# A change to a kernel

A Trainium2 kernel in raw Bass. Each change is traced through the code before it is run; then its result is given, and at the end why.

## The inputs

From the reference program:

~~~python
D_MODEL = 1024
BATCH = 1
SEQ = 512
DEPTH = 1
RET_HEADS = 4
RET_DK = 128
RET_DV = 256
RET_CHUNK = 128
DIFF_HEADS = 4
DIFF_DK = 128
DIFF_DV = 256
Q_BLOCK = 128
ROPE_THETA = 10000.0
N_GROUPS = 4
EXPERTS_PER_GROUP = 8
N_EXPERTS = 32
TOP_K = 2
D_EXPERT = 512
MOE_BLOCK = 128
EPS = 1e-6
RET_QK = 512
RET_V = 1024
DIFF_QK = 1024
DIFF_V = 1024
IN_OFFSETS = (512, 1024, 2048, 3072, 4096, 5120, 6144, 7168)
D_IN = 8192
CHUNK = 64
D_MIX = D_MODEL
ATTN_HEADS = 8
ATTN_KV_HEADS = 2
HEAD_DIM = 64
ATTN_GROUP = ATTN_HEADS // ATTN_KV_HEADS
WINDOW = 128
WIN_CHUNKS = WINDOW // CHUNK
BAND = (WIN_CHUNKS + 1) * CHUNK
D_ATTN = ATTN_HEADS * HEAD_DIM
D_KV = ATTN_KV_HEADS * HEAD_DIM
POOL_WINDOWS = (2, 4, 8, 16)
POOL_GROUPS = len(POOL_WINDOWS)
D_POOL = D_MIX - D_ATTN
POOL_GROUP_DIM = D_POOL // POOL_GROUPS
D_IN_2 = D_ATTN + 2 * D_KV + D_POOL
REL_BUCKETS = 32
REL_MAX_DIST = 128
PEER_KEYS = 128
PEER_EXPERTS = PEER_KEYS * PEER_KEYS
PEER_HEADS = 8
PEER_TOPK = 16
def setup_inputs(seed=0):
    out = dict(first_inputs(seed))
    for name, value in second_inputs(seed + 1).items():
        if name != "x":
            out[name + "_2"] = value
    return out
def setup_inputs(seed=0):
    import zlib
    import numpy as np
    out = dict(_drawn_inputs(seed))
    spreads = {}
    factors = {'lam_q1': 3.571,
     'lam_k1': 4.196,
     'lam_q2': 3.612,
     'lam_k2': 2.946,
     'diff_norm': 4.716,
     'b_router_group': 16.313,
     'b_router_expert': 4.253,
     'norm_final': 2.711,
     'norm1_g_2': 4.753,
     'q_norm_g_2': 8.0,
     'k_norm_g_2': 8.0,
     'attn_sinks_2': 8.0,
     'pool_scale_2': 14.675,
     'norm2_g_2': 64.0,
     'rel_bias_2': 4.399}
    for name, (base, spread) in spreads.items():
        noise = np.random.default_rng([zlib.crc32(name.encode()), seed]).standard_normal(out[name].shape)
        drawn = base * np.exp(spread * noise) if base else spread * noise
        out[name] = __import__('jax').numpy.asarray(drawn.astype(out[name].dtype))
    for name, factor in factors.items():
        out[name] = (out[name] * factor).astype(out[name].dtype)
    return out
~~~

## The kernel

This version passes the check below. Parts that the changes do not touch are left out, as marked.

~~~python
from contextlib import ExitStack
import concourse.bass as bass
from concourse import mybir
F32 = mybir.dt.float32
F32R = mybir.dt.float32r
I32 = mybir.dt.int32
U32 = mybir.dt.uint32
ACT = mybir.ActivationFunctionType
ALU = mybir.AluOpType
AX = mybir.AxisListType
P = 128
T = 512
TT = T // P
D = 1024
DC = D // P
HEADS = 4
DV = 256
EPS = 1e-6
LAMBDA_INIT = 0.2
ATT_SCALE = float(P) ** -0.5
SLAB = 4096
EXPERTS = 32
# ... lines 23 to 28 left out
HD = 64
# ... lines 30 to 40 left out
S_MOE = 22
S_IN2 = S_MOE + 3 * EXPERTS
# ... lines 43 to 51 left out
        self.sem, self.n = sem, 0
# ... lines 53 to 81 left out
def load_halves(m, sp, first, until):
    def one(s, half):
# ... lines 84 to 96 left out
def act_high(m, act, s, j, slot):
    first_block = isinstance(s, int) and s < S_MOE
    if j % 2 == 0:
        act.wait_ge(m.half_loaded[j // 2], s * 16 + (16 if first_block else 16 * (S_MOE + 2 - S_IN2)))
    if first_block:
        if s >= 1:
            act.wait_ge(m.products, 4 * s + j - 3)
    elif j == 0 and (not isinstance(s, int) or s >= S_IN2 + 2):
        act.wait_ge(m.products, 4 * s - 4)
    w = SLAB // 4
    act.activation(m.high[:, slot, j * w:(j + 1) * w], m.half_slab[:, j // 2, (j % 2) * w:(j % 2 + 1) * w],
                   ACT.Copy).then_inc(m.highs, 1)
def pool_low(m, pool, s, slot):
    w = SLAB // 4
    for j in range(4):
        pool.wait_ge(m.highs, split_number(s) + (j + 1))
        pool.tensor_tensor(m.low[:, slot, j * w:(j + 1) * w], m.half_slab[:, j // 2, (j % 2) * w:(j % 2 + 1) * w],
                           m.high[:, slot, j * w:(j + 1) * w].bitcast(F32), ALU.subtract).then_inc(m.lows, 1)
def split_ahead(m, nc, block, first, last):
    @block.sync
    def _(sp):
        load_halves(m, sp, first + 2, min(last + 3, S_MOE))
    @block.gpsimd
    def _(pool):
        for s in range(first + 1, min(last + 2, S_MOE)):
            pool_low(m, pool, s, 0)
# ... lines 123 to 126 left out
def pe_features(m, pe, s, acts, tiles=4):
    slot = s % m.split_slots
    for j in range(tiles):
        pe.wait_ge(m.lows, split_number(s) + j + 1)
        m.wait_bank(pe, s, j)
        for k in range(DC):
            at = slice((j * DC + k) * P, (j * DC + k + 1) * P)
# ... lines 134 to 136 left out
def pe_tokens(m, pe, s, acts):
    slot = s % m.split_slots
    for q in range(4):
        pe.wait_ge(m.lows, split_number(s) + q + 1)
        for j in range(TT):
            if q == 0:
                m.wait_bank(pe, s, j)
            for k in (2 * q, 2 * q + 1):
                tok, at = slice(j * P, (j + 1) * P), slice(k * 512, (k + 1) * 512)
# ... lines 146 to 148 left out
def split_acts(m, act, dve, source, high, low, counts, ahead=0):
# ... lines 150 to 155 left out
def stage_linear_split(nc, m, name, jobs, source=None):
    m.begin(jobs[0][0])
    with ExitStack() as own:
        acts_high, acts_low = m.sem(name + "_high"), m.sem(name + "_low")
        block = own.enter_context(nc.Block(no_gpsimd_drain=True))
        first, last = jobs[0][0], jobs[-1][0]
        @block.sync
        def _(sp):
            for s in range(first + 2, min(last + 3, S_WQ)):
                load_halves(m, sp, s, s + 1)
        @block.gpsimd
        def _(pool):
            for s in range(first + 1, min(last + 2, S_WQ)):
                pool_low(m, pool, s, s % 2)
        @block.tensor
        def _(pe):
            if source is not None:
                pe.wait_ge(acts_low, DC)
            for s, acts, _, _, _ in jobs:
                pe_features(m, pe, s, acts)
        @block.scalar
        def _(act):
            if source is not None:
                for k in range(DC):
                    act.activation(jobs[0][1][0][:, k, :], source[:, k, :], ACT.Copy).then_inc(acts_high, 1)
            for s in range(first, min(last + 1, S_WQ - 1)):
                for j in range(4):
                    act_high(m, act, s + 1, j, (s + 1) % 2)
        @block.vector
        def _(dve):
            chain = lambda instruction: m.chain(dve, instruction)
            if source is not None:
                high, low = jobs[0][1]
# ... lines 189 to 201 left out
def stage_modulation(nc, m):
    with ExitStack() as own:
        sb = lambda name, shape, dt=F32: own.enter_context(nc.sbuf_tensor(name, shape, dt))
# ... lines 205 to 211 left out
        turn = sb("turn", [P, T])
# ... lines 213 to 233 left out
        block = own.enter_context(nc.Block(no_gpsimd_drain=True))
# ... lines 235 to 242 left out
        def _(sp):
            for s in range(4):
                if s >= 3:
                    sp.wait_ge(m.ada_used, s - 2)
                sp.dma_start(ada[:, s % 3, :], d.w_ada[s]).then_inc(ada_loaded[s % 3], 16)
            sp.dma_start(m.xT[:, :, :], d.x).then_inc(xin, 16)
            sp.wait_ge(xin, 16)
# ... lines 250 to 271 left out
        def _(pe):
            pe.wait_ge(wide_ready, 1)
            pe.wait_ge(small, 16 * len(loads))
            for h in range(SWA_HEADS):
                if h >= 4:
                    pe.wait_ge(dist_sb, h - 3)
                pe.matmul(m.bank[h % 4][:, 0:VEC], rel_wide[:, h, :], buckets[:, :],
                          start=True, stop=True).then_inc(dist_mm, 1)
# ... lines 280 to 318 left out
    chain = lambda instruction: m.chain(dve, instruction)
# ... lines 320 to 322 left out
def stage_norm(nc, m, name, src, dst, scale, shift=None, work=None, prefetch=False):
    work = dst if work is None else work
    squares, total, root, scaled = m.norm_sems
    n = m.norms
    m.norms += 1
    with ExitStack() as own:
        rstd = own.enter_context(nc.sbuf_tensor(name + "_rstd", [P, T], F32))
        block = own.enter_context(nc.Block(no_gpsimd_drain=True))
        @block.sync
        def _(sp):
            if prefetch:
                load_first_expert(m, sp)
        @block.scalar
        def _(act):
            for k in range(DC):
                act.activation(work[:, k, :], src[:, k, :], ACT.Square).then_inc(squares, 1)
            act.wait_ge(total, n + 1)
            act.activation(rstd[:, :], m.bank[4][:, :], ACT.Sqrt, bias=m.eps[:, :], scale=1.0 / D).then_inc(root, 1)
            if shift is not None:
                for k in range(DC):
                    act.wait_ge(scaled, n * DC + k + 1)
                    act.activation(dst[:, k, :], dst[:, k, :], ACT.Identity, bias=shift[:, k:k + 1])
        @block.tensor
        def _(pe):
            for k in range(DC):
                pe.wait_ge(squares, n * DC + k + 1)
                mm = pe.matmul(m.bank[4][:, :], m.ones, work[:, k, :], start=(k == 0), stop=(k == DC - 1))
            mm.then_inc(total, 1)
        @block.vector
        def _(dve):
            dve.wait_ge(root, n + 1)
            m.chain(dve, dve.reciprocal(rstd[:, :], rstd[:, :]))
            for k in range(DC):
                dve.scalar_tensor_tensor(out=dst[:, k, :], in0=src[:, k, :], scalar=scale[:, k:k + 1],
                                         in1=rstd[:, :], op0=ALU.mult, op1=ALU.mult).then_inc(scaled, 1)
def stage_norm_split(nc, m, name, src, dst, scale, shift=None, first=None):
    squares, total, root, scaled = m.norm_sems
    n = m.norms
    m.norms += 1
    high, low = dst
    with ExitStack() as own:
        rstd = own.enter_context(nc.sbuf_tensor(name + "_rstd", [P, T], F32))
        work = own.enter_context(nc.sbuf_tensor(name + "_work", [P, DC, T], F32))
        rounded = m.sem(name + "_rounded")
        block = own.enter_context(nc.Block(no_gpsimd_drain=True))
        @block.sync
        def _(sp):
            if first is not None:
                load_halves(m, sp, first, first + 2)
        @block.gpsimd
        def _(pool):
            if first is not None:
                pool_low(m, pool, first, 0)
# ... lines 376 to 392 left out
        def _(pe):
            for k in range(DC):
                pe.wait_ge(squares, n * DC + k + 1)
                mm = pe.matmul(m.bank[4][:, :], m.ones, work[:, k, :], start=(k == 0), stop=(k == DC - 1))
            mm.then_inc(total, 1)
        @block.vector
        def _(dve):
            dve.wait_ge(root, n + 1)
            m.chain(dve, dve.reciprocal(rstd[:, :], rstd[:, :]))
            for k in range(DC):
                dve.scalar_tensor_tensor(out=work[:, k, :], in0=src[:, k, :], scalar=scale[:, k:k + 1],
                                         in1=rstd[:, :], op0=ALU.mult, op1=ALU.mult).then_inc(scaled, 1)
            for k in range(DC):
                dve.wait_ge(rounded, k + 1)
                if shift is None:
                    dve.tensor_tensor(low[:, k, :], work[:, k, :], high[:, k, :].bitcast(F32), ALU.subtract)
                else:
                    dve.scalar_tensor_tensor(out=low[:, k, :], in0=work[:, k, :], scalar=shift[:, k:k + 1],
                                             in1=high[:, k, :].bitcast(F32), op0=ALU.add, op1=ALU.subtract)
# ... lines 412 to 416 left out
        block = own.enter_context(nc.Block(no_gpsimd_drain=True))
# ... lines 418 to 420 left out
        def _(pe):
            for s, _, _ in rotated:
                pe_features(m, pe, s, acts)
            for s, _ in values:
                pe_tokens(m, pe, s, acts)
        @block.vector
        def _(dve):
            chain = lambda instruction: m.chain(dve, instruction)
            for s, dst, chunk in rotated:
                for j in range(4):
                    m.wait_product(dve, s, j)
                    acc = m.bank[j]
                    dve.tensor_tensor(straight[:, :], acc[:, :], m.rot_cos[:, :], ALU.mult)
                    dve.tensor_tensor(crossed[0:half, :], acc[half:P, :], m.rot_sin[half:P, :], ALU.mult)
                    chain(dve.tensor_tensor(crossed[half:P, :], acc[0:half, :], m.rot_sin[0:half, :], ALU.mult))
                    chain(dve.tensor_tensor(dst[:, chunk + j, :], straight[:, :], crossed[:, :], ALU.add))
                    dve.sem_inc(m.emptied, 1)
        @block.scalar
        def _(act):
            for s, _, _ in rotated:
                for j in range(4):
                    act_high(m, act, s + 1, j, 0)
            m.wait_emptied(act, 4 * len(rotated))
            for s, column in values:
                for j in range(4):
                    act_high(m, act, s + 1, j, 0)
                m.wait_product(act, s, 3)
                for j in range(TT):
                    act.activation(vals[:, j, column:column + 512], m.bank[j][:, :], ACT.Copy).then_inc(m.emptied, 1)
# ... lines 450 to 460 left out
def stage_retention(nc, m, qT, kT, vals, roT):
    with ExitStack() as own:
        sb = lambda name, shape: own.enter_context(nc.sbuf_tensor(name, shape, F32))
        decay = sb("decay", [P, HEADS, T])
        probs = sb("ret_probs", [P, 2, TT, T])
        squares = sb("ret_sq", [P, 2, T])
        std = sb("ret_std", [P, T])
        s = Names()
        s.decay, s.scores, s.weighted, s.out_ready, s.squares, s.total, s.root, s.normed = (
            m.sem(f"ret_{x}") for x in ("decay", "scores", "weighted", "out", "squares", "total", "root", "normed"))
        block = own.enter_context(nc.Block(no_gpsimd_drain=True))
# ... lines 472 to 475 left out
        def _(sp):
            sp.dma_start(decay[:, :, :], m.dram.decay).then_inc(s.decay, 16)
            sp.wait_ge(s.decay, 16)
# ... lines 479 to 505 left out
        def _(act):
            for h in range(HEADS):
                head_norm_act(m, act, o_banks[h % 2], ss_bank, squares, std, h, s)
        @block.vector
        def _(dve):
            chain = lambda instruction: m.chain(dve, instruction)
            dve.wait_ge(s.decay, 16)
            def weigh(h):
                if h >= 2:
                    dve.wait_ge(s.out_ready, h - 1)
                for j in range(TT):
                    dve.wait_ge(s.scores, TT * h + (1 if j == 0 else TT))
                    dve.tensor_tensor(probs[:, h % 2, j, j * P:T], score[j],
                                      decay[:, h, 0:T - j * P], ALU.mult).then_inc(s.weighted, 1)
            weigh(0)
            for h in range(HEADS):
                if h + 1 < HEADS:
                    weigh(h + 1)
                dve.wait_ge(s.root, h + 1)
                chain(dve.reciprocal(std[:, :], std[:, :]))
                for c in range(2):
                    last = dve.tensor_tensor(roT[:, 2 * h + c, :], o_banks[h % 2][c][:, :], std[:, :], ALU.mult)
                last.then_inc(s.normed, 1)
def stage_linear(nc, m, name, jobs, source=None, modulates=False):
    m.begin(jobs[0][0])
    gates = {"times_silu": ACT.Silu, "sigmoid": ACT.Sigmoid}
    with ExitStack() as own:
# ... lines 533 to 536 left out
        block = own.enter_context(nc.Block(no_gpsimd_drain=True))
        tiles = [(job, j) for job in jobs for j in range(4)]
        h0 = m.act_splits
        first, last = jobs[0][0], jobs[-1][0]
# ... lines 541 to 561 left out
        def _(pool):
            for s in range(first + 1, min(last + 2, S_MOE)):
                pool_low(m, pool, s, 0)
        @block.tensor
        def _(pe):
            for s, acts, needed, _, _, _ in jobs:
                if needed:
                    pe.wait_ge(low_count, h0 + needed)
                pe_features(m, pe, s, acts)
# ... lines 571 to 592 left out
        def _(dve):
# ... lines 594 to 598 left out
            for (s, _, _, kind, ops, into), j in tiles:
                dst, at = ops[0], ops[1] + j
# ... lines 601 to 643 left out
def stage_diff(nc, m, qT, kT, vals, doT):
    units = [(h, t) for h in range(HEADS) for t in range(TT)]
    with ExitStack() as own:
        sb = lambda name, shape: own.enter_context(nc.sbuf_tensor(name, shape, F32))
# ... lines 648 to 650 left out
        squares = sb("diff_sq", [P, 2, T])
# ... lines 652 to 656 left out
        block = own.enter_context(nc.Block(no_gpsimd_drain=True))
# ... lines 658 to 661 left out
        def _(pe):
# ... lines 663 to 670 left out
            def turn(u):
                h, t = units[u]
                pe.wait_ge(s.mixed, u + 1)
                if u >= 1:
                    pe.wait_ge(s.turned_sb, u)
                for j in range(t + 1):
                    mm = pe.transpose(t_bank[:, j * P:(j + 1) * P], p[:, u % 2, 0, j * P:(j + 1) * P], m.ident)
                mm.then_inc(s.turned, 1)
# ... lines 679 to 744 left out
        def _(dve):
            chain = lambda instruction: m.chain(dve, instruction)
            def normed(h):
                dve.wait_ge(s.root, h + 1)
                chain(dve.reciprocal(std[:, :], std[:, :]))
                for c in range(2):
                    last = dve.scalar_tensor_tensor(out=doT[:, 2 * h + c, :], in0=o_bank[c][:, :],
# ... lines 752 to 769 left out
            for u, (h, t) in enumerate(units):
# ... lines 771 to 775 left out
                mixed = p[:, u % 2, 0, 0:w]
# ... lines 777 to 783 left out
def stage_route(nc, m, hT):
    E = EXPERTS
    with ExitStack() as own:
        sb = lambda name, shape, dt=F32: own.enter_context(nc.sbuf_tensor("rt_" + name, shape, dt))
# ... lines 788 to 811 left out
        one = sb("one", [P, 2, TT])
# ... lines 813 to 818 left out
        rows = sb("rows", [P, 2, D])
# ... lines 820 to 822 left out
        turned, rows_ready = m.sem("rt_turned"), m.sem("rt_rows")
        rows_out = [m.sem(f"rt_rows_out{i}") for i in range(2)]
        block = own.enter_context(nc.Block(no_gpsimd_drain=True))
# ... lines 826 to 828 left out
        def _(sp):
            sp.dma_start(w_r[:, :, :], d.w_router).then_inc(loads, 16)
            sp.dma_start(b_r[:, :], d.b_router.to_broadcast([P, 36])).then_inc(loads, 16)
            for t in range(TT):
                sp.wait_ge(rows_ready, 2 * (t + 1))
                sp.dma_start(d.h_rows[t * P:(t + 1) * P, :], rows[:, t % 2, :]).then_inc(rows_out[t % 2], 16)
            for i in range(2):
                sp.wait_ge(rows_out[i], 16 * TT // 2)
# ... lines 837 to 861 left out
        def _(act):
            for t in range(TT):
                if t >= 2:
                    act.wait_ge(rows_out[t % 2], 16 * (t // 2))
                for i in range(2):
                    act.wait_ge(turned, 2 * t + i + 1)
                    act.activation(rows[:, t % 2, i * 512:(i + 1) * 512], m.bank[4 + i][:, :], ACT.Copy).then_inc(rows_ready, 1)
            act.wait_ge(gx_ready, 1)
            act.activation(gexp[:, :, :], gexp[:, :, :], ACT.Exp).then_inc(gx_done, 1)
            act.activation(m.pair_w[:, 1, :], m.pair_w[:, 1, :], ACT.Exp).then_inc(gx_done, 1)
        @block.vector
        def _(dve):
# ... lines 874 to 890 left out
            for t in range(TT):
                last = dve.tensor_tensor(e_in[:, t, :].rearrange("p (g e) -> p g e", g=GROUPS),
# ... lines 893 to 902 left out
            for k in range(2):
                last = dve.tensor_tensor(hot[:, k, :, :], bcast(iota[:, 0:E], 1, TT), bcast(picked[:, k, :], 2, E), ALU.is_equal)
# ... lines 905 to 959 left out
            dve.sem_inc(dest_ready, 1)
        @block.gpsimd
        def _(pool):
            pool.wait_ge(dest_ready, 1)
            pool.dma_start(d.slot_token.rearrange("(p b) o -> p (b o)", b=BLOCKS), zeros[:, :]).then_inc(zeroed, 16)
            pool.wait_ge(zeroed, 16)
            pool.wait_ge(dest_ready, 2)
            for k in range(2):
                for t in range(TT):
                    pool.indirect_dma_start(
                        out=d.slot_token, out_offset=bass.IndirectOffsetOnAxis(ap=dest_t[:, k, t:t + 1], axis=0),
                        in_=ids[:, k, t:t + 1], in_offset=None).then_inc(scattered, 16)
            pool.wait_ge(scattered, 16 * 2 * TT)
            pool.dma_start(m.pairs[:, :], d.slot_token.rearrange("(p b) o -> p (b o)", b=BLOCKS)).then_inc(table, 16)
            pool.wait_ge(table, 16)
def stage_experts(nc, m):
    F = 512
# ... lines 977 to 979 left out
    with ExitStack() as own:
        sb = lambda name, shape, dt=F32: own.enter_context(nc.sbuf_tensor("moe_" + name, shape, dt))
# ... lines 982 to 995 left out
        block = own.enter_context(nc.Block(no_gpsimd_drain=True))
# ... lines 997 to 1016 left out
        def _(sp):
            for p in range(2, COUNT):
                for h in range(2):
                    if p >= 3:
                        sp.wait_ge(m.lows, slabs_before(p - 3) + 2 * h + 2)
                    sp.dma_start(raw(p, h), m.weights[slab_at[p]][:, h * half:(h + 1) * half]).then_inc(m.moe_loaded[p % 3][h], 16)
            e = sp.value_load(m.steer[0:1, 0:1], min_val=0, max_val=EXPERTS - 1)
            for i in range(2):
                sp.wait_ge(m.lows, slabs_before(COUNT + i - 3) + 4)
                sp.dma_start(m.over_w[i], m.weights[bass.ds(e * 3 + (S_MOE + i), 1)].rearrange("a p n -> (a p) n")
                             ).then_inc(m.over_gu[0], 16)
# ... lines 1028 to 1054 left out
        def _(pe):
# ... lines 1056 to 1069 left out
            def into_hidden(i, p, bank, h):
                pe.wait_ge(m.lows, slabs_before(p) + 2 * h + 2)
                for k in range(4 * h, 4 * h + 4):
                    at, cols = slice(k * P, (k + 1) * P), slice(k * F, (k + 1) * F)
# ... lines 1074 to 1088 left out
            def down(i):
# ... lines 1090 to 1093 left out
                for k in range(4):
                    if k % 2 == 0:
                        pe.wait_ge(m.lows, slabs_before(p) + k + 2)
                    for n in range(2):
                        at, cols = slice(k * P, (k + 1) * P), slice(k * D + n * F, k * D + (n + 1) * F)
# ... lines 1099 to 1116 left out
        def _(act):
            def highs(p):
                if p >= 2:
                    act.wait_ge(m.products, slabs_before(p - 1))
                for h in range(2):
                    wait_raw(act, p, h)
                    act.activation(m.high[:, p % 2, h * half:(h + 1) * half], raw(p, h), ACT.Copy).then_inc(m.highs, 2)
            def turned(i):
                for n in range(2):
# ... lines 1126 to 1128 left out
                    act.activation(x_high[:, i % 2, n * F:(n + 1) * F], m.bank[4 + n][:, :], ACT.Copy).then_inc(xt_high, 1)
# ... lines 1130 to 1134 left out
            def hidden(i):
# ... lines 1136 to 1138 left out
                act.activation(hid_high[:, :], m.bank[6][:, :], ACT.Copy).then_inc(hidt_high, 1)
            def out(i):
# ... lines 1141 to 1143 left out
                for n in range(2):
                    act.activation(y[:, i % 2, n * F:(n + 1) * F], m.bank[2 + n][:, :], ACT.Copy).then_inc(y_sb, 1)
# ... lines 1146 to 1164 left out
        def _(dve):
            def low(p, h):
                part = slice(h * half, (h + 1) * half)
                dve.wait_ge(m.highs, slabs_before(p) + 2 * h + 2)
                dve.tensor_tensor(m.low[:, p % 2, part], raw(p, h), m.high[:, p % 2, part].bitcast(F32),
                                  ALU.subtract).then_inc(m.lows, 2)
            def turned(i):
                for n in range(2):
                    part = slice(n * F, (n + 1) * F)
                    dve.wait_ge(xt_high, 2 * i + n + 1)
                    dve.tensor_tensor(x_low[:, i % 2, part], m.bank[4 + n][:, :], x_high[:, i % 2, part].bitcast(F32),
                                      ALU.subtract).then_inc(xt_low, 1)
# ... lines 1177 to 1182 left out
            def hidden_low(i):
                dve.wait_ge(hidt_high, i + 1)
                dve.tensor_tensor(hid_low[:, :], m.bank[6][:, :], hid_high[:, :].bitcast(F32), ALU.subtract).then_inc(hidt_low, 1)
            chain = lambda instruction: m.chain(dve, instruction)
            dve.memset(x[:, :, :], 0.0)
            dve.memset(m.over_x[:, :, :], 0.0)
            chain(dve.tensor_copy(pair_f[:, :], m.pairs[:, :]))
            chain(dve.tensor_scalar(second_f[:, :], pair_f[:, :], float(T), float(T), ALU.is_ge, ALU.mult))
            chain(dve.tensor_tensor(m.tokens[:, :], pair_f[:, :], second_f[:, :], ALU.subtract))
            dve.sem_inc(named, 1)
            turned(0)
            low(0, 0)
            low(0, 1)
            turned(1)
            low(1, 0)
            low(1, 1)
            for i in range(E):
                if i + 1 < E:
                    low(at_gate(i + 1), 0)
                    low(at_gate(i + 1), 1)
                hidden(i)
                low(at_down(i), 0)
                hidden_low(i)
                low(at_down(i), 1)
                if i + 1 < E:
                    low(at_up(i + 1), 0)
# ... lines 1209 to 1258 stand in the diff
        sb = lambda name, shape: own.enter_context(nc.sbuf_tensor("in2_" + name, shape, F32))
        squares = sb("sq", [P, 2, T])
        std = sb("std", [P, 2, T])
        run = sb("run", [P, 2, T])
        tail = sb("tail", [P, 16])
        sq_ready, total, root, normed = (m.sem(f"in2_{v}") for v in ("sq", "total", "root", "normed"))
        block = own.enter_context(nc.Block(no_gpsimd_drain=True))
        heads = [(S_IN2, j) for j in range(4)] + [(S_IN2 + 2, 0)]
        @block.sync
        def _(sp):
            load_halves(m, sp, S_IN2 + 2, S_IN2 + 5)
        @block.gpsimd
        def _(pool):
            for s in range(S_IN2 + 1, S_IN2 + 4):
                pool_low(m, pool, s, s % 2)
        @block.tensor
        def _(pe):
            def norm(n):
                pe.wait_ge(sq_ready, n + 1)
                if n >= 2:
                    pe.wait_ge(root, n - 1)
                pe.matmul(m.bank[4 + n % 2][:, :], m.halves, squares[:, n % 2, :], start=True, stop=True).then_inc(total, 1)
            pe_features(m, pe, S_IN2, hT)
            for n in range(4):
                norm(n)
            pe_features(m, pe, S_IN2 + 1, hT)
            pe_features(m, pe, S_IN2 + 2, hT, tiles=1)
            norm(4)
            slot = (S_IN2 + 2) % 2
            pe.wait_ge(m.lows, split_number(S_IN2 + 3))
            m.wait_bank(pe, S_IN2 + 2, 1)
            for t in range(TT):
                for k in range(DC):
                    tok, at = slice(t * P, (t + 1) * P), slice(D + k * P, D + (k + 1) * P)
                    mm = three_passes(pe, m.bank[1][:, tok], [hT[0][:, k, tok], hT[1][:, k, tok]],
# ... lines 1294 to 1296 left out
        def _(act):
            for n, (s, j) in enumerate(heads):
# ... lines 1299 to 1305 left out
                act.activation(squares[:, n % 2, :], m.bank[j][:, :], ACT.Square).then_inc(sq_ready, 1)
# ... lines 1307 to 1311 left out
                act.activation(std[:, n % 2, :], m.bank[4 + n % 2][:, :], ACT.Sqrt, bias=m.eps[:, :],
                               scale=1.0 / HD).then_inc(root, 1)
            act.wait_ge(m.products, 4 * (S_IN2 + 3))
            act.activation(vals[:, :, :], m.bank[1][:, :].rearrange("p (t n) -> p t n", n=P), ACT.Copy)
        @block.vector
        def _(dve):
            chain = lambda instruction: m.chain(dve, instruction)
            def head(n, dst, gain):
                s, j = heads[n]
                dve.wait_ge(root, n + 1)
# ... lines 1322 to 1324 left out
                dve.sem_inc(normed, 1)
                dve.sem_inc(m.emptied, 1)
# ... lines 1327 to 1329 left out
            for g in range(4):
                m.wait_product(dve, S_IN2 + 1, g)
                chain(dve.tensor_copy(poolT[:, g, :], m.bank[g][:, :]))
                dve.sem_inc(m.emptied, 1)
# ... lines 1334 to 1350 left out
def stage_window(nc, m, qT, kT, vals, d_pool, cat):
    with ExitStack() as own:
        sb = lambda name, shape: own.enter_context(nc.sbuf_tensor("swa_" + name, shape, F32))
# ... lines 1354 to 1361 left out
        loads, scores, shifted, exped, probs, turned, turned_sb, out_ready, out_sb, sinks_e, pooled, scored = (
            m.sem(f"swa_{v}") for v in ("loads", "scores", "shifted", "exped", "probs", "turned", "turned_sb", "out",
                                        "out_sb", "sinks", "pooled", "scored"))
        block = own.enter_context(nc.Block(no_gpsimd_drain=True))
        d = m.dram
        @block.sync
        def _(sp):
            for h in range(H):
                sp.dma_start(bias[:, h, :], d.bias_band[h]).then_inc(loads, 16)
            sp.dma_start(pool_w[:, :, :], d.pool_w).then_inc(loads, 16)
            sp.wait_ge(loads, 16 * (H + 1))
# ... lines 1373 to 1376 left out
        def _(pe):
# ... lines 1378 to 1395 left out
            for u, (t, half) in enumerate(units):
                first = first_key(t) // P
# ... lines 1398 to 1404 left out
                mm.then_inc(turned, 1)
# ... lines 1406 to 1418 left out
        def _(act):
# ... lines 1420 to 1427 left out
            for u, (t, half) in enumerate(units):
                if u + 1 < len(units):
                    exponents(u + 1)
                first = first_key(t) // P
                act.wait_ge(turned, u + 1)
                if u >= 2:
                    act.wait_ge(out_ready, u - 1)
                act.activation(pT[:, 8 * half:8 * half + 8, :].rearrange("p (h b) q -> p h b q", b=2)[:, :, first:, :],
                               m.psum[:, 4:6, :].rearrange("p k (h b q) -> p (k h) b q", b=2, q=P)[:, :, first:, :],
                               ACT.Copy).then_inc(turned_sb, 1)
        @block.vector
        def _(dve):
# ... lines 1440 to 1447 left out
            def shift(u):
# ... lines 1449 to 1452 left out
                if u >= 2:
                    dve.wait_ge(turned, u - 1)
                chain(dve.tensor_tensor(own_sc, m.psum[:, 2 * half:2 * half + 2, :].rearrange(
                    "p k (h j) -> p (k h) j", j=BAND)[:, :, lo:], bias[:, mine, lo:], ALU.add))
                dve.sem_inc(scored, 1)
# ... lines 1458 to 1460 left out
                dve.tensor_tensor(es[:, half, :], m.sinks[:, mine], mx[:, half, :], ALU.subtract).then_inc(shifted, 1)
# ... lines 1462 to 1480 left out
def stage_peer(nc, m, h, xT):
    H, K, N = PH, TOPK, PK
    RING, ROWS_AHEAD = 4, 5
# ... lines 1484 to 1491 left out
    QUADS = GATE_TOKENS // 4
# ... lines 1493 to 1495 left out
    squares, total, root, scaled = m.norm_sems
    norm = m.norms
# ... lines 1498 to 1504 left out
    with ExitStack() as own:
        sb = lambda name, shape, dt=F32: own.enter_context(nc.sbuf_tensor("pe_" + name, shape, dt))
        raw = sb("raw", [P, RING, D])
        high = sb("high", [P, RING, D], F32R)
        low = sb("low", [P, RING, D], F32R)
        with ExitStack() as part:
            pb = lambda name, shape, dt=F32: part.enter_context(nc.sbuf_tensor("pe_" + name, shape, dt))
            work, rstd = pb("work", [P, DC, T]), pb("rstd", [P, T])
        with ExitStack() as part:
            pb = lambda name, shape, dt=F32: part.enter_context(nc.sbuf_tensor("pe_" + name, shape, dt))
            sc = pb("sc", [P, TT, 2 * H, N])
        with ExitStack() as part:
            pb = lambda name, shape, dt=F32: part.enter_context(nc.sbuf_tensor("pe_" + name, shape, dt))
# ... lines 1518 to 1520 left out
        with ExitStack() as part:
            pb = lambda name, shape, dt=F32: part.enter_context(nc.sbuf_tensor("pe_" + name, shape, dt))
            cand, cand2 = pb("cand", [P, H, K * K]), pb("cand2", [P, H, K * K])
        with ExitStack() as part:
            pb = lambda name, shape, dt=F32: part.enter_context(nc.sbuf_tensor("pe_" + name, shape, dt))
            coef_high0, coef_low0 = pb("coef_high", [P, 4, DENSE], F32R), pb("coef_low", [P, 4, DENSE], F32R)
        hot = sb("hot", [P, 2, 2, HOT, N])
        with ExitStack() as part:
            pb = lambda name, shape, dt=F32: part.enter_context(nc.sbuf_tensor("pe_" + name, shape, dt))
            subkeys, q = pb("subkeys", [P, 2 * H, N]), pb("q", [P, 2, T])
        rows = sb("rows", [P, ROWS_AHEAD, D])
        with ExitStack() as part:
            pb = lambda name, shape, dt=F32: part.enter_context(nc.sbuf_tensor("pe_" + name, shape, dt))
# ... lines 1534 to 1561 left out
        block = own.enter_context(nc.Block(no_gpsimd_drain=True))
# ... lines 1563 to 1602 left out
        def _(pe):
            def features(g, first, width):
# ... lines 1605 to 1608 left out
                for k in range(DC):
                    at = slice(k * P, (k + 1) * P)
# ... lines 1611 to 1621 left out
            def turn(t):
                pe.wait_ge(ranked, t + 1)
                if t >= 2:
                    pe.wait_ge(turned_sb, t - 1)
                for i in range(3):
                    mm = pe.transpose(m.bank[7][:, i * P:(i + 1) * P], res[:, i, :, :].rearrange("p h k -> p (h k)"), m.ident)
                mm.then_inc(turned, 1)
# ... lines 1629 to 1667 left out
            for v in range(N):
# ... lines 1669 to 1673 left out
                for k in range(DC):
                    at = slice(k * P, (k + 1) * P)
# ... lines 1676 to 1686 left out
        def _(act):
# ... lines 1688 to 1696 left out
            def gate_batch(b):
                act.wait_ge(hot_ready, b + 1)
                for c in range(HOT):
                    one = hot[:, b % 2, 0, c, :]
                    last = act.activation(one, one, ACT.Identity, scale=e_turned[:, 2, HOT * b + c:HOT * b + c + 1])
                last.then_inc(gated, 1)
            def table_out_of(b):
                for quad in (2 * b, 2 * b + 1):
                    block_of, at = quad // QUADS, quad % QUADS
# ... lines 1706 to 1795 left out
        def _(dve):
# ... lines 1797 to 1819 left out
            def second_rank(t, step):
                square = lambda tile: tile[:, :, :].rearrange("p h (i j) -> p h i j", j=K)
# ... lines 1822 to 1859 left out
                else:
# ... lines 1861 to 1864 left out
                    if t == 0:
# ... lines 1866 to 1870 left out
                        dve.sem_inc(placed, 1)
                    dve.sem_inc(ranked, 1)
            def hots(b):
# ... lines 1874 to 1879 left out
                for i in range(2):
                    last = dve.tensor_tensor(hot[:, b % 2, i, :, :], bcast(iota, 1, HOT),
# ... lines 1882 to 1888 left out
            def add_row(k):
# ... lines 1890 to 1892 left out
                if k < 2:
                    dve.tensor_scalar(sums[:, k, :], rows[:, slot, :], row_coef[:, k:k + 1], None, ALU.mult).then_inc(adds, 1)
# ... lines 1895 to 1910 left out
            dve.wait_ge(root, norm + 1)
            chain(dve.reciprocal(rstd[:, :], rstd[:, :]))
            for k in range(DC):
                dve.scalar_tensor_tensor(out=work[:, k, :], in0=xT[:, k, :], scalar=m.vec[:, 4, k:k + 1],
                                         in1=rstd[:, :], op0=ALU.mult, op1=ALU.mult).then_inc(scaled, 1)
            for k in range(DC):
                dve.wait_ge(rounded, k + 1)
                dve.tensor_tensor(low_in[:, k, :], work[:, k, :], high_in[:, k, :].bitcast(F32), ALU.subtract).then_inc(h_lows, 1)
# ... lines 1919 to 1938 left out
            for v in range(N):
# ... lines 1940 to 1943 left out
                while row < adds_by(v):
                    add_row(row)
                    row += 1
                    if row == N:
                        dve.wait_ge(adds, N)
                        dve.tensor_tensor(sums[:, 0, :], sums[:, 0, :], sums[:, 1, :], ALU.add).then_inc(summed, 1)
                if v % 4 == 2 and v // 4 + 1 < N // 4:
                    coef_rest(v // 4 + 1)
            for k in range(DC):
                dve.wait_ge(out_ready, k + 1)
                dve.tensor_tensor(xT[:, k, :], m.bank[k][:, :], xT[:, k, :], ALU.add).then_inc(done_out, 1)
def stage_overflow(nc, m):
    F = 512
    with ExitStack() as own:
        sb = lambda name, shape, dt=F32: own.enter_context(nc.sbuf_tensor("ov_" + name, shape, dt))
        xT = sb("xT", [P, D])
# ... lines 1960 to 1969 left out
        block = own.enter_context(nc.Block(no_gpsimd_drain=True))
# ... lines 1971 to 2042 left out
        def _(act):
            def turned(b):
                act.wait_ge(xt_mm, b + 1)
                for i in range(2):
                    act.activation(xT[:, i * F:(i + 1) * F], m.bank[4 + i][:, :], ACT.Copy).then_inc(xt_sb, 1)
            def body(b):
# ... lines 2049 to 2055 left out
                act.activation(hidT[:, :], m.bank[6][:, :], ACT.Copy).then_inc(hidt_sb, 1)
# ... lines 2057 to 2072 left out
def program(nc, d):
    with ExitStack() as ctx:
        m = Names()
        m.dram = d
        m.weights = d.weights
        held = lambda name: ctx.enter_context(nc.semaphore(name))
        m.sem = lambda name: nc.alloc_semaphore(name=name)
        keep = lambda name, shape, dt=F32: ctx.enter_context(nc.sbuf_tensor(name, shape, dt))
        m.psum = ctx.enter_context(nc.psum_tensor("psum", [P, 8, 512], F32))
        m.bank = [m.psum[:, i, :] for i in range(8)]
# ... lines 2083 to 2087 left out
        m.chain = Chain(held("vector_order"))
        m.emptied, m.emptied_after = held("banks_emptied"), 0
        m.gate_ready, m.gate_used, m.gates = held("gate_ready"), held("gate_used"), 0
        m.norm_sems, m.norms = [held(f"norm_{x}") for x in ("squares", "total", "root", "scaled")], 0
        m.const = keep("const", [P, C_END])
        m.ident = m.const[:, C_IDENT:C_IDENT + P]
        m.ones = m.const[:, C_ONES:C_ONES + P]
        m.halves = m.const[:, C_HALVES:C_HALVES + P]
        m.causal = m.const[:, C_CAUSAL:C_CAUSAL + P]
        m.before = m.const[:, C_BEFORE:C_BEFORE + P]
        m.vec = keep("vec", [P, 5, DC])
# ... lines 2099 to 2101 left out
        m.mod = keep("mod", [P, 48])
        m.b_ada, m.raw = keep("b_ada", [P, 48]), keep("mod_raw", [P, 48])
        m.ada_loaded, m.ada_used, m.c_ready = [held(f"ada_loaded{i}") for i in range(3)], held("ada_used"), held("c_ready")
        m.scale = keep("scale", [P, 2, DC])
# ... lines 2106 to 2109 left out
        m.pair_w = keep("pair_w", [P, 2, TT])
        m.steer = keep("steer", [P, 8], I32)
        m.xT = keep("xT", [P, DC, T])
        xT = m.xT
        before_stages = nc.snapshot_sems()
        with ExitStack() as first:
# ... lines 2116 to 2132 left out
            with ExitStack() as parts:
                ro = [parts.enter_context(nc.sbuf_tensor(name, [P, DC, T], F32R)) for name in ("ro_high", "ro_low")]
# ... lines 2135 to 2139 left out
            with ExitStack() as qkv:
                qb = lambda name, shape: qkv.enter_context(nc.sbuf_tensor(name, shape, F32))
                qT, kT, vals = qb("diff_q", [P, DC, T]), qb("diff_k", [P, DC, T]), qb("diff_v", [P, TT, D])
                stage_project(nc, m, "diffp", [(S_DQ, qT, 0), (S_DQ + 1, qT, 4), (S_DK, kT, 0), (S_DK + 1, kT, 4)],
                              [(S_DV, 0), (S_DV + 1, 512)], h, vals)
                stage_diff(nc, m, qT, kT, vals, roT)
            with ExitStack() as parts:
                do = [parts.enter_context(nc.sbuf_tensor(name, [P, DC, T], F32R)) for name in ("do_high", "do_low")]
                other = parts.enter_context(nc.sbuf_tensor("diff_gate", [P, DC, T], F32))
                stage_linear(nc, m, "mix_out", [
                    (S_GD, h, 0, "sigmoid", (other, 0), None), (S_GD + 1, h, 0, "sigmoid", (other, 4), None),
                    (S_DO, do, DC, "add_times", (merged, 0, other), h),
                    (S_DO + 1, do, DC, "add_times", (merged, 4, other), h),
                    (S_OUT, h, 2 * DC, "add_scaled", (xT, 0, m.mod[:, 16:24]), None),
                    (S_OUT + 1, h, 2 * DC, "add_scaled", (xT, 4, m.mod[:, 16:24]), None)], source=(roT, do[0], do[1]))
        block_one = ctx.enter_context(ExitStack())
        m.half_slab = block_one.enter_context(nc.sbuf_tensor("half_slab_moe", [P, 4, SLAB // 2], F32))
        m.high, m.low = (block_one.enter_context(nc.sbuf_tensor(name, [P, 2, SLAB], F32R)) for name in ("slab_high_moe", "slab_low_moe"))
        hT = block_one.enter_context(nc.sbuf_tensor("hT", [P, DC, T], F32))
        stage_norm(nc, m, "norm_ffn", xT, hT, m.scale[:, 1, :], m.mod[:, 24:32], prefetch=True)
        stage_route(nc, m, hT)
        m.over_x = block_one.enter_context(nc.sbuf_tensor("over_x", [P, 2, D], F32))
        m.spare_slab = hT[:, :, :].rearrange("p c t -> p (c t)")
        m.over_w = [m.half_slab[:, 2 * i:2 * i + 2, :].rearrange("p a n -> p (a n)") for i in range(2)]
        m.moe_loaded = [[m.sem(f"moe_loaded{i}_{h}") for h in range(2)] for i in range(3)]
# ... lines 2165 to 2172 stand in the diff
        h = [keep("h_high", [P, DC, T], F32R), keep("h_low", [P, DC, T], F32R)]
        with ExitStack() as second:
            wb = lambda name, shape, dt=F32: second.enter_context(nc.sbuf_tensor(name, shape, dt))
# ... lines 2176 to 2182 stand in the diff
                qT, kT, vals = ab("swa_q", [P, 4, T]), ab("swa_k", [P, T]), ab("swa_v", [P, TT, P])
                d_pool = ab("d_pool", [P, 4, T])
                with ExitStack() as pool:
                    poolT = pool.enter_context(nc.sbuf_tensor("pooled", [P, 4, T], F32))
                    stage_in2(nc, m, h, qT, kT, vals, poolT, d_pool)
                stage_window(nc, m, qT, kT, vals, d_pool, cat)
            stage_linear_split(nc, m, "out2", [(S_OUT2, h, "add", xT, 0), (S_OUT2 + 1, h, "add", xT, 4)], source=cat)
        stage_peer(nc, m, h, xT)
def kernel(**inputs):
    import numpy as np
    import concourse.bacc as bacc
    from concourse.bass_utils import run_bass_kernel_spmd
    a = {k: np.asarray(v) for k, v in inputs.items()}
    def rows_of(w, tiles=4):
        return w.reshape(DC, P, tiles, P).transpose(1, 2, 0, 3).reshape(P, -1)
    def wide(w):
        return w.reshape(-1, P, w.shape[1]).transpose(1, 0, 2).reshape(P, -1)
    def cut(w):
        return [w[:, i:i + 512] for i in range(0, w.shape[1], 512)]
    w_in, w_in2 = a["w_in"][0], a["w_in_2"][0]
    col = cut(w_in)
# ... lines 2204 to 2285 left out
    d.y_rows = scratch("y_rows", (2 * T, D))
# ... lines 2287 to 2295 left out
~~~

## The check

Each version is built for the chip and then run in the instruction-level simulator with its race detector on. The run must end, and the outputs must be finite and agree with the reference within bounds. A version can fail by a data race, a semaphore race, a deadlock, NaN or inf, wrong values, a read of memory that it has not written, or a refusal by the build. The simulator fills memory that was never written with NaN and refuses most reads of bytes that still belong to an earlier tile.

## Change 1, to the kernel above

~~~diff
--- before.py
+++ after.py
@@ -1209,50 +1209,137 @@
                     low(at_up(i + 1), 1)
                 if i + 2 < E:
                     turned(i + 2)
-def stage_combine(nc, m, xT):
+def stage_between(nc, m, xT, h, first):
+    high, low = h
     with ExitStack() as own:
-        rows = own.enter_context(nc.sbuf_tensor("cmb_rows", [P, 2, 2, D], F32))
-        arrived = [m.sem(f"cmb_in{i}") for i in range(2)]
-        mixed, turned, added = (m.sem(f"cmb_{v}") for v in ("mixed", "turned", "added"))
+        sb = lambda name, shape, dt=F32: own.enter_context(nc.sbuf_tensor("btw_" + name, shape, dt))
+        rows = sb("rows", [P, 2, 2, D])
+        squares = sb("squares", [P, 2, 2, DC, P])
+        root = sb("root", [P, 2, 2, P])
+        work = sb("work", [P, 2, DC, P])
+        gains = sb("gains", [P, DC])
+        arrived = [m.sem(f"btw_in{i}") for i in range(2)]
+        (weighed, mixed, turned, added, squared, summed, with_eps, rooted, scaled, rounded, lowered) = (
+            m.sem(f"btw_{v}") for v in ("weighed", "mixed", "turned", "added", "squared", "summed", "with_eps", "rooted",
+                                        "scaled", "rounded", "lowered"))
         block = own.enter_context(nc.Block(no_gpsimd_drain=True))
+        tile_of = lambda tensor, t: tensor[:, :, t * P:(t + 1) * P]
         @block.sync
         def _(sp):
             for t in range(TT):
                 if t >= 2:
                     sp.wait_ge(turned, 2 * (t - 1))
                 for k in range(2):
-                    first = k * T + t * P
-                    sp.dma_start(rows[:, t % 2, k, :], m.dram.y_rows[first:first + P, :]).then_inc(arrived[t % 2], 16)
-        @block.vector
-        def _(dve):
-            chain = lambda instruction: m.chain(dve, instruction)
-            def mix(t):
-                dve.wait_ge(arrived[t % 2], 32 * (t // 2 + 1))
-                y0, y1 = rows[:, t % 2, 0, :], rows[:, t % 2, 1, :]
-                chain(dve.tensor_scalar(y0, y0, m.pair_w[:, 0, t:t + 1], None, ALU.mult))
-                dve.scalar_tensor_tensor(out=y0, in0=y1, scalar=m.pair_w[:, 1, t:t + 1], in1=y0,
-                                         op0=ALU.mult, op1=ALU.add).then_inc(mixed, 1)
-            mix(0)
+                    at = k * T + t * P
+                    sp.dma_start(rows[:, t % 2, k, :], m.dram.y_rows[at:at + P, :]).then_inc(arrived[t % 2], 16)
+                if t == 1:
+                    load_halves(m, sp, first, first + 2)
+        @block.gpsimd
+        def _(pool):
+            pool_low(m, pool, first, 0)
+        @block.scalar
+        def _(act):
+            def weigh(t):
+                act.wait_ge(arrived[t % 2], 32 * (t // 2 + 1))
+                act.activation(rows[:, t % 2, 0, :], rows[:, t % 2, 0, :], ACT.Copy, scale=m.pair_w[:, 0, t:t + 1]).then_inc(weighed, 1)
+            def square(t):
+                act.wait_ge(added, t + 1)
+                if t >= 2:
+                    act.wait_ge(summed, t - 1)
+                act.activation(squares[:, t % 2, 0, :, :], tile_of(xT, t), ACT.Square).then_inc(squared, 1)
+                for k in range(DC):
+                    last = act.activation(squares[:, t % 2, 1, k, :], xT[:, k, t * P:(t + 1) * P], ACT.Square,
+                                          scale=m.vec[:, 2, k:k + 1])
+                last.then_inc(squared, 1)
+            def roots(t):
+                act.wait_ge(with_eps, t + 1)
+                act.activation(root[:, t % 2, :, :], root[:, t % 2, :, :], ACT.Sqrt).then_inc(rooted, 1)
+            def round_off(t):
+                act.wait_ge(scaled, t + 1)
+                act.activation(tile_of(high, t), work[:, t % 2, :, :], ACT.Copy).then_inc(rounded, 1)
+            weigh(0)
+            weigh(1)
             for t in range(TT):
-                if t + 1 < TT:
-                    mix(t + 1)
-                for k in range(DC):
-                    dve.wait_ge(turned, 2 * t + k // 4 + 1)
-                    out = xT[:, k, t * P:(t + 1) * P]
-                    dve.scalar_tensor_tensor(out=out, in0=m.bank[2 * (t % 2) + k // 4][:, (k % 4) * P:(k % 4 + 1) * P],
-                                             scalar=m.mod[:, 40 + k:41 + k], in1=out, op0=ALU.mult,
-                                             op1=ALU.add).then_inc(added, 1)
+                square(t)
+                act_high(m, act, first, t, 0)
+                if t >= 1:
+                    round_off(t - 1)
+                roots(t)
+                if t + 2 < TT:
+                    weigh(t + 2)
+            round_off(TT - 1)
         @block.tensor
         def _(pe):
-            for t in range(TT):
+            def turn(t):
                 pe.wait_ge(mixed, t + 1)
                 if t >= 2:
-                    pe.wait_ge(added, DC * (t - 1))
+                    pe.wait_ge(added, t - 1)
                 for k in range(DC):
                     mm = pe.transpose(m.bank[2 * (t % 2) + k // 4][:, (k % 4) * P:(k % 4 + 1) * P],
                                       rows[:, t % 2, 0, k * P:(k + 1) * P], m.ident)
                     if k % 4 == 3:
                         mm.then_inc(turned, 1)
+            turn(0)
+            for t in range(TT):
+                if t + 1 < TT:
+                    turn(t + 1)
+                if t >= 2:
+                    pe.wait_ge(with_eps, t - 1)
+                for i in range(2):
+                    pe.wait_ge(squared, 2 * t + i + 1)
+                    for k in range(DC):
+                        mm = pe.matmul(m.bank[4 + 2 * (t % 2) + i][:, 0:P], m.ones, squares[:, t % 2, i, k, :],
+                                       start=(k == 0), stop=(k == DC - 1))
+                mm.then_inc(summed, 1)
+        @block.vector
+        def _(dve):
+            chain = lambda instruction: m.chain(dve, instruction)
+            def mix(t):
+                dve.wait_ge(weighed, t + 1)
+                dve.scalar_tensor_tensor(out=rows[:, t % 2, 0, :], in0=rows[:, t % 2, 1, :], scalar=m.pair_w[:, 1, t:t + 1],
+                                         in1=rows[:, t % 2, 0, :], op0=ALU.mult, op1=ALU.add).then_inc(mixed, 1)
+            def add(t):
+                for k in range(DC):
+                    dve.wait_ge(turned, 2 * t + k // 4 + 1)
+                    out = xT[:, k, t * P:(t + 1) * P]
+                    last = dve.scalar_tensor_tensor(out=out, in0=m.bank[2 * (t % 2) + k // 4][:, (k % 4) * P:(k % 4 + 1) * P],
+                                                    scalar=m.mod[:, 40 + k:41 + k], in1=out, op0=ALU.mult, op1=ALU.add)
+                last.then_inc(added, 1)
+            def norm(t):
+                dve.wait_ge(summed, t + 1)
+                one, two = (m.bank[4 + 2 * (t % 2) + i][:, 0:P] for i in range(2))
+                inverse = root[:, t % 2, :, :]
+                chain(dve.tensor_scalar(inverse[:, 0, :], one, 1.0 / D, EPS, ALU.mult, ALU.add))
+                chain(dve.tensor_scalar(inverse[:, 1, :], two, 1.0 / D, None, ALU.mult))
+                chain(dve.scalar_tensor_tensor(out=inverse[:, 1, :], in0=inverse[:, 0, :], scalar=EPS, in1=inverse[:, 1, :],
+                                               op0=ALU.mult, op1=ALU.add))
+                dve.sem_inc(with_eps, 1)
+            def finish(t):
+                inverse = root[:, t % 2, :, :]
+                dve.wait_ge(rooted, t + 1)
+                chain(dve.reciprocal(inverse, inverse))
+                for k in range(DC):
+                    x = xT[:, k, t * P:(t + 1) * P]
+                    last = dve.scalar_tensor_tensor(out=work[:, t % 2, k, :], in0=x, scalar=gains[:, k:k + 1],
+                                                    in1=inverse[:, 1, :], op0=ALU.mult, op1=ALU.mult)
+                last.then_inc(scaled, 1)
+                for k in range(DC):
+                    x = xT[:, k, t * P:(t + 1) * P]
+                    last = dve.scalar_tensor_tensor(out=x, in0=x, scalar=m.vec[:, 2, k:k + 1],
+                                                    in1=inverse[:, 0, :], op0=ALU.mult, op1=ALU.mult)
+                dve.wait_ge(rounded, t + 1)
+                dve.tensor_tensor(tile_of(low, t), work[:, t % 2, :, :], tile_of(high, t).bitcast(F32), ALU.subtract)
+            chain(dve.tensor_tensor(gains[:, :], m.vec[:, 2, :], m.vec[:, 3, :], ALU.mult))
+            mix(0)
+            add(0)
+            mix(1)
+            for t in range(TT):
+                if t + 1 < TT:
+                    add(t + 1)
+                norm(t)
+                if t + 2 < TT:
+                    mix(t + 2)
+                finish(t)
 def stage_in2(nc, m, hT, qT, kT, vals, poolT, d_pool):
     m.begin(S_IN2)
     with ExitStack() as own:
@@ -2165,8 +2252,6 @@
         m.over_gu, m.over_x_in = [[m.sem(f"over_{x}{i}") for i in range(2)] for x in ("gu", "x")]
         stage_experts(nc, m)
         stage_overflow(nc, m)
-        stage_combine(nc, m, xT)
-        stage_norm(nc, m, "norm_final", xT, xT, m.vec[:, 2, :], work=hT)
         block_one.close()
         nc.clear_and_free_semaphores(nc.allocated_since(before_stages))
         nc.all_engine_barrier()
@@ -2176,7 +2261,7 @@
             m.half_slab = wb("half_slab", [P, 2, SLAB // 2])
             m.high, m.low = wb("slab_high", [P, 2, SLAB], F32R), wb("slab_low", [P, 2, SLAB], F32R)
             m.split_slots = 2
-            stage_norm_split(nc, m, "norm1", xT, h, m.vec[:, 3, :], first=S_IN2)
+            stage_between(nc, m, xT, h, S_IN2)
             cat = wb("cat", [P, DC, T])
             with ExitStack() as attention:
                 ab = lambda name, shape: attention.enter_context(nc.sbuf_tensor(name, shape, F32))
~~~

### Trace

Step 1, the hunks in order.
- Hunk 1 replaces `stage_combine` with `stage_between`. New SBUF: rows (16 KiB per partition), squares (16 KiB), root (2 KiB), work (8 KiB), gains. PSUM banks 0-3 take the transposes, 4-7 the sums. Eleven new semaphores plus `arrived`. The sync queue now runs `load_halves(m, sp, first, first + 2)` inside its row loop. Pool runs `pool_low(first, 0)`. ScalarE does weigh, square, `act_high`, roots, round_off.
- Hunk 2 drops `stage_combine` and the `norm_final` call from block one.
- Hunk 3 replaces `stage_norm_split(... first=S_IN2)` with `stage_between(nc, m, xT, h, S_IN2)`, after the semaphore clear and barrier.

Step 2, the arithmetic. Before: x1 = x·g2/sqrt(a), with a = mean(x²)+EPS, then h = x1·g3/sqrt(mean(x1²)+EPS). Since mean(x1²) = S2/a, with S2 = mean((x·g2)²), h = x·g2·g3/sqrt(S2 + EPS·a). The code forms `inverse[:, 0, :]` = a and `inverse[:, 1, :]` = S2 + EPS·a, takes roots and reciprocals, and uses `gains` = g2·g3 with index 1 and g2 with index 0. The algebra agrees.

Step 3, inputs across the moved boundary. `m.pair_w`, `m.vec`, `m.mod`, `m.const` and `m.xT` are `keep` allocations, so `block_one.close()` leaves them alone. `y_rows` is DRAM scratch. The new stage starts after the block that the old reader followed, plus a barrier. `m.norms` and `norm_sems` both lose two uses together, since each removed stage advanced its own numbers; `norm = m.norms` in `stage_peer` stays consistent.

Step 4, reuse of the new buffers. `squares[:, t % 2]` at t=2 waits `summed` ≥ 1, which is tile 0's sums. Banks 4 and 5 at t=2 wait `with_eps` ≥ 1, posted after chained DVE reads of tile 0. Banks 0 and 1 at t=2 wait `added` ≥ 1, tile 0's last add. Rows at t=2 wait `turned` ≥ 2, both halves of tile 0's transposes; those follow `mixed`, so the DVE reads of both rows are over. `work[:, 0]` is rewritten in finish(2), after finish(0) waited on `rounded` ≥ 1. These counts close.

Step 5, operand rules. DVE instructions take at most one tensor input from PSUM: `in0=m.bank[...]` with `in1=out` in SBUF, and norm reads `one` and `two` in separate instructions. Transposes go to PSUM and all Pool operands are SBUF. `ACT.Copy` with a `[P, 1]` scale is accepted by the ISA description of ACTIVATE; the Trainium skill does not say whether a builder check restricts Copy.

Step 6, the staging slab. `first` = S_IN2 = 22 + 96 = 118, slot 118 % 2 = 0, matching `pool_low(m, pool, first, 0)` and `act_high(m, act, first, t, 0)`. Here `m.half_slab` is `[P, 2, SLAB // 2]`: two halves, one slab in all. Both `act_high` and `pool_low` address it as `m.half_slab[:, j // 2, ...]` with no slab index, so slab 119 lands on the bytes of slab 118. The upper bound of `load_halves` is exclusive, as `load_halves(m, sp, s, s + 1)` for one s shows, so the call loads 118 and then 119.

Step 7, what must hold slab 119 back. The body of `load_halves` (lines 84 to 96) is left out. What the printed lines fix is the need: half 0 of slab 119 overwrites what `pool_low` reads for j = 0 and 1, and half 1 what it reads for j = 2 and 3. A load ordered after those reads has to follow `m.lows` (or something as late) for each half. The expert stage prints exactly such a wait, `sp.wait_ge(m.lows, slabs_before(p - 3) + 2 * h + 2)`. In the removed `stage_norm_split` this wait was harmless if Pool and ScalarE could get through slab 118 with no further help from sync.

Step 8, does slab 118's consumption now need sync? Question: can `act_high(first, 1)` run while the sync queue stands inside `load_halves`?
Sync, in order: t=0 two row loads; t=1 two row loads (no waits); then `if t == 1: load_halves(...)`, which issues both halves of 118, then waits for lows of j = 0, 1 before half 0 of 119. Only after this comes t=2, with its row loads.
ScalarE, in order: weigh(0), weigh(1); t=0: square(0), `act_high(first, 0)`, roots(0), then `if t + 2 < TT: weigh(t + 2)`, which is weigh(2). That does `act.wait_ge(arrived[0], 32 * (2 // 2 + 1))` = 64. Tile 0 gave 32; the other 32 come only from tile 2's two row loads, which sync has not issued.
Next on ScalarE would be t=1, with `act_high(first, 1)`, behind weigh(2).

Step 9, closing the cycle. Pool has done j=0 and waits for the next `m.highs`, which only `act_high(first, 1)` gives. Sync waits for the low of j=1. ScalarE waits for `arrived[0]` ≥ 64, which needs sync's t=2. So sync → Pool → ScalarE → sync. The queues are in order and no other instruction increments these semaphores. It does not depend on timing. Even had weigh(2) stood later, half 1 of slab 119 needs j = 2, and `act_high(first, 2)` follows square(2), which waits `added` ≥ 3, hence tile 2's rows again: the same cycle a second way.

Step 10, the other reading of the hidden body. If slab 119's load did not wait, it would write half 0 while ScalarE and Pool still read slab 118, a race that the earlier version, which passes, would have had as well. So the wait is the consistent reading.

Step 11, space. At this scope half_slab 16, high and low slabs 64, h 32, xT 16 and the new 42 KiB make about 170 KiB plus small constants, with `cat` allocated only afterwards; the limit of about 208 KiB is not near.

Step 12, weighing. The numbers, buffer reuse and moved reads hold up. The placement of `load_halves` between the row loads of tiles 1 and 2 makes sync wait for work that itself waits for tile 2's rows. That stop is met on every schedule, so the forecast is a deadlock in `stage_between`, with sync in `load_halves` and ScalarE in weigh(2).

Verdict before the run: it deadlocks (chance of passing: 4 in 100).

### Result

The version deadlocked.

~~~text
DeadlockException: Deadlock detected!
simulate(): machine quiescent with 32 timeline(s) still parked — deadlock:
  core 0 I-11616: parked on SemWait { wait: SyncWait { sync_type: semaphore, id: 108, ant_name: Some("slab_lows"), wait_mode: sem_ge_imm, wait_value: Some(474), wait_reg: None }, receive_overhead_ns: 0 }
  core 0 I-11630: parked on SemWait { wait: SyncWait { sync_type: semaphore, id: 107, ant_name: Some("slab_highs"), wait_mode: sem_ge_imm, wait_value: Some(474), wait_reg: None }, receive_overhead_ns: 35 }
  core 0 I-11656: parked on SemWait { wait: SyncWait { sync_type: semaphore, id: 123, ant_name: Some("btw_in0"), wait_mode: sem_ge_imm, wait_value: Some(64), wait_reg: None }, receive_overhead_ns: 8 }
[cut]
~~~

## Trying a fix

Steps 8 and 9 found this cycle. `slab_lows` 474 is sync inside `load_halves`, `slab_highs` 474 is Pool at j = 1 (4 * 118 + 2), and `btw_in0` 64 is `weigh(2)`. The message is cut. Tile 2's row loads must be issued before sync can stop there.

~~~diff
--- before.py
+++ after.py
@@ -1233,6 +1233,5 @@
                     at = k * T + t * P
                     sp.dma_start(rows[:, t % 2, k, :], m.dram.y_rows[at:at + P, :]).then_inc(arrived[t % 2], 16)
-                if t == 1:
-                    load_halves(m, sp, first, first + 2)
+            load_halves(m, sp, first, first + 2)
         @block.gpsimd
         def _(pool):
~~~

Sync now issues all row loads first. Their waits, `turned` at least 2 and 4, need only `weigh(0)`, `weigh(1)`, `mix(0)`, `add(0)`, `mix(1)` and two turns, none of which needs slab 118. ScalarE then reaches every `act_high`, so the lows that slab 119 waits for arrive. Counts and space do not change. The remaining risk is a race or a value outside its bounds later in `stage_between`, which the stop hid; the traced orders of tiles, banks and `work` hold. Chance of passing: 88 in 100.

The patched version passed the check.

The run confirms that the deadlock is gone and that no second fault lay behind it in the simulator; the patched version was not run on a chip. The patch cures the fault but orders more than it must: slab 118's load also stands behind the `turned` waits of tiles 2 and 3, so its place among the row loads is given up. Reading the 474s as j = 1 guessed at the left-out `split_number`.

## Why change 1 failed

The rule is in-order issue: a wait on the sync queue holds back each load printed after it, so it must not wait for an increment that can come only after one of those loads. The wait inside `load_halves` is not printed; the other waits of the cycle are, and the message and the patched run bear the rule out.

Before the change, sync in `stage_norm_split` had only `load_halves`, and the row loads stood in `stage_combine`. A chip would hang too: the Trainium skill's page on debugging hangs lists unsatisfiable semaphore waits as a cause (not run).

The trace in hindsight. The forecast was right, and steps 8 and 9 decided it.

Step 9 overstates: "no other instruction increments these semaphores". `stage_experts` also has `.then_inc(m.highs, 2)` and `.then_inc(m.lows, 2)`, and `act_high` and `pool_low` run in other stages; the true fact is that none of those can run at that point, and the cycle stands.

Steps 6 to 8 rested on the left-out body of `load_halves`, and step 10 on the earlier version's pass. The printed wait on `slab_lows` supports that reading. The second route in step 9, through `square(2)`, was not reached, and the patched version lacks it too, since its rows no longer stand behind slab 119.

To carry over. When a stage's prefetch is moved in among other loads on one in-order queue, check whether the prefetch's buffer-reuse wait depends on an engine that first needs a load standing later on that queue.
